# A change to a kernel

A Trainium2 kernel in raw Bass. Each change is traced through the code before it is run; then its result is given, and at the end why.

## The inputs

From the reference program:

~~~python
D_MODEL = 1024
BATCH = 1
SEQ = 256
DEPTH = 2
MEM_LEN = 256
HEAD_DIM = 64
N_SELF_HEADS = 12
N_KV_HEADS_SWA = 3
N_CROSS_HEADS = 4
SWA_WINDOW = 128
BLOCK = 128
ROPE_THETA = 10000.0
D_FF = 3584
N_EXPERTS = 8
TOP_K = 2
RMS_EPS = 1e-6
N_MIXERS = 2
MAX_START = 4096
SELF_W = N_SELF_HEADS * HEAD_DIM
KV_W_SWA = N_KV_HEADS_SWA * HEAD_DIM
CROSS_W = N_CROSS_HEADS * HEAD_DIM
IN_W_SWA = SELF_W + 2 * KV_W_SWA + CROSS_W
IN_W_SB = 3 * SELF_W + CROSS_W
MIX_W = SELF_W + CROSS_W
kernel_name = "hybrid_swa_stickbreak_memx_moe"
_drawn_inputs = setup_inputs
def setup_inputs(seed: int = 0) -> dict:
    key = jax.random.key(seed)
    ks = jax.random.split(key, 32)
    f32 = jnp.float32
    def nrm(k, shape, fan_in):
        return jax.random.normal(k, shape, f32) * (fan_in ** -0.5)
    def gain(k):
        return 1.0 + 0.05 * jax.random.normal(k, (D_MODEL,), f32)
    x = jax.random.normal(ks[0], (BATCH, SEQ, D_MODEL), f32)
    mem = jax.random.normal(ks[1], (BATCH, MEM_LEN, D_MODEL), f32)
    start = jax.random.randint(ks[2], (BATCH, 1), 0, MAX_START, dtype=jnp.int32)
    positions = start + jnp.arange(SEQ, dtype=jnp.int32)[None, :]
    return {
        "x": x,
        "mem": mem,
        "positions": positions,
        "l0_attn_pre_g": gain(ks[3]),
        "l0_mem_g": gain(ks[4]),
        "l0_w_in": nrm(ks[5], (D_MODEL, IN_W_SWA), D_MODEL),
        "l0_w_mem_kv": nrm(ks[6], (D_MODEL, 2 * CROSS_W), D_MODEL),
        "l0_sinks": 0.5 * jax.random.normal(ks[7], (N_SELF_HEADS,), f32),
        "l0_w_out": nrm(ks[8], (MIX_W, D_MODEL), MIX_W),
        "l0_attn_post_g": gain(ks[9]),
        "l0_ffn_pre_g": gain(ks[10]),
        "l0_w_gate": nrm(ks[11], (D_MODEL, D_FF), D_MODEL),
        "l0_w_up": nrm(ks[12], (D_MODEL, D_FF), D_MODEL),
        "l0_w_down": nrm(ks[13], (D_FF, D_MODEL), D_FF),
        "l0_ffn_post_g": gain(ks[14]),
        "l1_attn_pre_g": gain(ks[15]),
        "l1_mem_g": gain(ks[16]),
        "l1_w_in": nrm(ks[17], (D_MODEL, IN_W_SB), D_MODEL),
        "l1_w_mem_kv": nrm(ks[18], (D_MODEL, 2 * CROSS_W), D_MODEL),
        "l1_w_out": nrm(ks[19], (MIX_W, D_MODEL), MIX_W),
        "l1_attn_post_g": gain(ks[20]),
        "l1_ffn_pre_g": gain(ks[21]),
        "l1_w_router": nrm(ks[22], (D_MODEL, N_EXPERTS), D_MODEL),
        "l1_w_gate": nrm(ks[23], (N_EXPERTS, D_MODEL, D_FF), D_MODEL),
        "l1_w_up": nrm(ks[24], (N_EXPERTS, D_MODEL, D_FF), D_MODEL),
        "l1_w_down": nrm(ks[25], (N_EXPERTS, D_FF, D_MODEL), D_FF),
        "l1_ffn_post_g": gain(ks[26]),
    }
def setup_inputs(seed=0):
    import zlib
    import numpy as np
    out = dict(_drawn_inputs(seed))
    spreads = {}
    factors = {'l1_mem_g': 8.0}
    for name, (base, spread) in spreads.items():
        noise = np.random.default_rng([zlib.crc32(name.encode()), seed]).standard_normal(out[name].shape)
        drawn = base * np.exp(spread * noise) if base else spread * noise
        out[name] = __import__('jax').numpy.asarray(drawn.astype(out[name].dtype))
    for name, factor in factors.items():
        out[name] = (out[name] * factor).astype(out[name].dtype)
    return out
~~~

## The kernel

This version passes the check below. Parts that the changes do not touch are left out, as marked.

~~~python
from contextlib import ExitStack
import concourse.bass as bass
from concourse import mybir
P = 128
D = 1024
KD = D // P
S = 256
NT = S // P
HD = 64
NH = 12
NKV = 3
NC = 4
# ... lines 13 to 15 left out
FB = 512
NB = FF // FB
CB = FB // P
# ... lines 19 to 24 left out
EPS = 1e-6
# ... lines 26 to 39 left out
ACT = mybir.ActivationFunctionType
AX = mybir.AxisListType
F32 = mybir.dt.float32
F32R = mybir.dt.float32r
BF16 = mybir.dt.bfloat16
I32 = mybir.dt.int32
U32 = mybir.dt.uint32
NORMS = ["l0_mem_g", "l0_attn_pre_g", "l0_attn_post_g", "l0_ffn_pre_g", "l1_mem_g", "l0_ffn_post_g",
         "l1_attn_pre_g", "l1_attn_post_g", "l1_ffn_pre_g", "l1_ffn_post_g"]
# ... lines 49 to 55 stand in the diff
PAIR_COUNT = {p: n + 1 for n, p in enumerate(PAIRS)}
PAIR_BEFORE = {p: PAIRS[n - 2] for n, p in enumerate(PAIRS) if n >= 2}
MIX1 = (6, 4)
TURN = (1, 1, 4, 4, 4, 4, 0, 7)
USED_TURN = 27
class Banks:
    def __init__(self, filled, drained):
        self.filled, self.drained = filled, drained
        self.count = [0] * len(filled)
        self.at = {}
    def fill(self, label, bank, j=0):
        n = self.count[bank]
        self.count[bank] += 1
        self.at[label] = (bank, n + 1)
        return self.drained[bank], n + j * TURN[bank]
    def full(self, label, j=0):
        bank, n = self.at[label]
        return self.filled[bank], n + j * TURN[bank]
    def empty(self, label, j=0):
        bank, n = self.at[label]
        return self.drained[bank], n + j * TURN[bank]
    def full_sem(self, label):
        return self.filled[self.at[label][0]]
    def empty_sem(self, label):
        return self.drained[self.at[label][0]]
def trunk(nc, t):
    with ExitStack() as ctx:
        def sb(name, shape, dt=F32):
            return ctx.enter_context(nc.sbuf_tensor(name, shape, dt))
        def sem(name):
            return ctx.enter_context(nc.semaphore(name))
# ... lines 87 to 93 left out
        hres = sb("hres", [P, NT, D])
        memb = sb("memb", [P, NT, D])
        xn = sb("xn", [P, NT, D])
        reg_a = sb("reg_a", [P, 2 * D])
        reg_b = sb("reg_b", [P, 2 * D])
        mixT = sb("mixT", [P, KD, S])
        gains = sb("gains", [P, NG, D])
# ... lines 101 to 109 left out
        before = work[:, P:2 * P]
# ... lines 111 to 118 left out
        mhalf = sb("mhalf", [P, 1])
        halfpi = sb("halfpi", [P, 1])
        ssq = sb("ssq", [P, len(NORMS), NT])
        rstd = sb("rstd", [P, len(NORMS), NT])
# ... lines 123 to 159 left out
        psum = ctx.enter_context(nc.psum_tensor("psum", [P, 8, 512], F32))
        memT = reg_a[:, :].rearrange("p (k s) -> p k s", k=KD)
        xT = reg_b[:, :].rearrange("p (k s) -> p k s", k=KD)
        probs = reg_a[:, :].rearrange("p (u b h k) -> p u b h k", u=2, b=2, h=2)
        probsT0 = reg_b[:, :].rearrange("p (u b h k q) -> p u b h k q", u=2, b=2, h=2, k=2)
        probsT1 = xn[:, :, :].rearrange("p u (b h k q) -> p u b h k q", b=2, h=2, k=2)
        rope_q = reg_a[:, 0:1024].rearrange("p (u c) -> p u c", u=2)
        rope_a = reg_a[:, 1024:1536]
        rope_b = reg_a[:, 1536:2048]
        soft = memb[:, :, :].rearrange("p t d -> p (t d)")[:, 0:1536].rearrange("p (u b c) -> p u b c", u=2, b=2)
        stick = xn[:, :, :].rearrange("p t d -> p (t d)")[:, 0:1536].rearrange("p (u b c) -> p u b c", u=2, b=2)
# ... lines 171 to 174 left out
        vm = work[:, 5120:5632].rearrange("p (t c) -> p t c", t=NT)
        qcT = mixT[:, 6:8, :]
        kdup = mixT[:, 0:3, :].rearrange("p k s -> p (k s)").rearrange("p (t g u c) -> p t g u c", t=NT, g=NKV, u=2)
        act0 = work[:, 0:1024].rearrange("p (t c) -> p t c", t=2)
        hid0 = work[:, 1024:3072].rearrange("p (u t c) -> p u t c", u=2, t=NT)
        act1 = act0
        hid1 = work[:, 1024:2048].rearrange("p (u c) -> p u c", u=2)
        pick = work[:, 2560:2816].rearrange("p (t s) -> p t s", t=NT)
        x_rows = work[:, 3072:4096]
# ... lines 184 to 189 stand in the diff
        def unit(u, layer, i, tt):
            if layer == 0 and i < NKV:
                return u, layer, i, tt, qT, kT, (0, (tt + 1) * P), v, 0
            return u, layer, i, tt, qcT, kmT, (0, MEM), vm, 0
        UNITS0 = [unit(NT * i + tt, 0, i, tt) for i in range(NKV + 1) for tt in range(NT)]
        UNITS1 = [unit(len(UNITS0) + tt, 1, NKV, tt) for tt in range(NT)]
        def probsT(u):
            return (probsT0 if u < len(UNITS0) else probsT1)[:, u % 2]
        def bank(b, lo=0, hi=512):
            return psum[:, b, lo:hi]
# ... lines 200 to 208 left out
        gain_in = [sem(f"gain{i}_in") for i in range(NG)]
        consts, ident_ok = sem("consts"), sem("ident_ok")
        summed, rstd_ok, scaled, added = sem("summed"), sem("rstd_ok"), sem("scaled"), sem("added")
# ... lines 212 to 225 left out
        whole = sem("whole")
        sp_step = sem("sp_step")
        bk = Banks(filled, drained)
# ... lines 229 to 275 left out
        def _(pe):
            n_raw = [0]
            class Block:
# ... lines 279 to 283 left out
                def at(self, k, lo, hi):
                    return raw_at(self.n + k // 4, 4, self.w)[:, k % 4, lo:hi]
                def done(self, label):
                    free_after[self.n] = free_after[self.n + 1] = bk.full(label)
# ... lines 288 to 293 left out
            def turn(norm, tag, banks, tiles=range(NT), src=xn):
                for tt in tiles:
                    pe.wait_ge(scaled, NORM_COUNT[norm, tt])
                    for hf in range(2):
                        label = (tag, tt, hf)
                        begin(label, banks[2 * tt + hf])
                        for c in range(4):
                            k = 4 * hf + c
                            ins = pe.transpose(bank(banks[2 * tt + hf], c * P, (c + 1) * P),
                                               src[:, tt, k * P:(k + 1) * P], ident[:, :])
# ... lines 304 to 309 left out
            def memory_kv(layer, srcT, banks):
                w = Block()
                begin(("kmT", layer), banks[0])
                for c in range(2):
                    for k in range(KD):
                        ins = pe.matmul(bank(banks[0], c * S, (c + 1) * S), w.at(k, c * P, (c + 1) * P),
# ... lines 316 to 318 left out
                for tt in range(NT):
                    for k in range(KD):
                        ins = pe.matmul(bank(banks[1], tt * 256, (tt + 1) * 256),
                                        srcT[:, k, tt * P:(tt + 1) * P], w.at(k, 256, 512),
# ... lines 323 to 325 left out
            def rows(label, b, srcT, tt, w, lo, hi, at=0, first=True, last=True):
                if first:
                    begin(label, b)
                for k in range(KD):
                    ins = pe.matmul(bank(b, at, at + hi - lo), srcT[:, k, tt * P:(tt + 1) * P],
                                    w.at(k, lo, hi), start=(k == 0), stop=(k == KD - 1))
# ... lines 332 to 334 left out
            def turned_cols(label, b, w, los):
                begin(label, b)
                for i, lo in enumerate(los):
                    for k in range(KD):
                        ins = pe.matmul(bank(b, i * S, (i + 1) * S), w.at(k, lo, lo + P), xT[:, k, :],
# ... lines 340 to 364 left out
            def weigh(u, i, nk, val, kt0, bb=None):
# ... lines 366 to 369 left out
                for s2 in range(2):
                    for b in range(2):
                        h = (0 if i < NKV else 2 * s2 + b) * HD + (i * HD if i < NKV else 0)
                        for kt in range(nk):
                            ins = pe.matmul(psum[HD * b:HD * b + HD, bb, s2 * P:(s2 + 1) * P],
# ... lines 375 to 388 left out
            def project_out(layer, last_unit_labels):
# ... lines 390 to 392 left out
                for tt in range(NT):
                    for hf in range(2):
                        if tt == 0:
                            ws.append(Block())
                        rows(("mix", layer, tt, hf), 2 * tt + hf, mixT, tt, ws[hf], 0, FB)
                for hf in range(2):
                    ws[hf].done(("mix", layer, NT - 1, hf))
# ... lines 400 to 406 left out
            for tt in range(NT):
                rows(("qa", tt), tt, xT, tt, w, 0, 512)
            w.done(("qa", 1))
            w = Block()
            for tt in range(NT):
                rows(("qb", tt), 2 + tt, xT, tt, w, 0, 512)
            w.done(("qb", 1))
            w = Block(P)
            for tt in range(NT):
                rows(("vc", tt), 6 + tt, xT, tt, w, 0, P)
# ... lines 417 to 421 left out
            for n, (tag, tt) in enumerate([("a", 0), ("a", 1), ("b", 0), ("b", 1)]):
# ... lines 423 to 425 left out
                b = bk.at[label][0]
# ... lines 427 to 449 left out
            def gate_up(kind, b, tt):
# ... lines 451 to 453 left out
                for half in range(2):
# ... lines 455 to 457 left out
                    for c in range(4):
                        k = 4 * half + c
                        x = [y[:, k, tt * P:(tt + 1) * P] for y in (x_hi, x_lo)]
                        ins = thrice(bank(bk.at[label][0]), x, [y[:, c, :] for y in w], k == 0, k == KD - 1)
# ... lines 462 to 466 left out
                if tt == NT - 1:
                    cut_free[m] = bk.full(label)
# ... lines 469 to 475 left out
            def down(b, tt):
                if b == 0:
                    for hf in range(2):
                        begin(("y0", tt, hf), 2 * tt + hf)
                pe.wait_ge(*bk.empty(("h0T", b, tt)))
                for half in range(2):
# ... lines 482 to 484 left out
                    for hf in range(2):
# ... lines 486 to 490 left out
                        if b == NB - 1 and half == 1:
                            end(ins, ("y0", tt, hf))
                    if tt == NT - 1:
                        if b == NB - 1 and half == 1:
                            cut_free[m] = bk.full(("y0", tt, 1))
# ... lines 496 to 519 left out
            turn(MEM1, "mem1T", (4, 5, 6, 4), src=memb)
# ... lines 521 to 526 left out
            for c in range(2):
                for k in range(KD):
                    ins = pe.matmul(bank(4, c * S, (c + 1) * S), w.at(k, c * P, (c + 1) * P), memT[:, k, :],
# ... lines 530 to 533 left out
            for tt in range(NT):
                if tt == 1:
                    turn(PRE1, "x1T", (0, 1, 2, 3), [1])
                for k in range(KD):
                    ins = pe.matmul(bank(5, tt * 256, (tt + 1) * 256), memT[:, k, tt * P:(tt + 1) * P],
                                    w.at(k, 256, 512), start=(k == 0), stop=(k == KD - 1))
# ... lines 540 to 542 left out
            class HeadBlock:
# ... lines 544 to 547 left out
                def at(self, k, lo, hi):
                    return raw_at(self.n, KD, 256)[:, k, lo:hi]
                def done(self):
                    free_after[self.n] = bk.full(self.label)
# ... lines 552 to 577 left out
            def stick_weigh(p, bb):
                pe.wait_ge(stick_b, PAIR_COUNT[p])
                begin(("os", p), bb)
                for b in range(2):
                    h = (2 * p + b) * HD
                    o = psum[HD * b:HD * b + HD, bb, :]
# ... lines 584 to 588 left out
            def drained_all(*labels):
                for label in labels:
                    pe.wait_ge(*bk.empty(label))
            w = Block()
            for tt in range(NT):
                rows(("v1b", tt), 6 + tt, xT, tt, w, 0, 256)
# ... lines 595 to 607 left out
            for tt in range(NT):
                rows(("v1a", tt), 6 + tt, xT, tt, w, 0, 512)
# ... lines 610 to 634 left out
            def mix_part(tt, ks, last):
                for hf in range(2):
                    label = ("mix", 1, tt, hf)
# ... lines 638 to 640 left out
                    for k in ks:
                        ins = pe.matmul(bank(b), mixT[:, k, tt * P:(tt + 1) * P], wo[hf].at(k, 0, FB),
# ... lines 643 to 659 left out
            for tt in range(NT):
                turn(FPRE1, "f1T", (2, 3, 6, 7), [tt])
                turned("f1T", tt)
                for k in range(KD):
                    ins = pe.matmul(bank(0, tt * NE, (tt + 1) * NE), xT[:, k, tt * P:(tt + 1) * P],
# ... lines 665 to 674 left out
            def gather(labels, waits):
                for hf in range(2):
                    s, n = waits[hf]
                    pe.wait_ge(s, n)
                    for c in range(4):
                        k = 4 * hf + c
                        for tt in range(NT):
                            ins = pe.matmul(bank(4 + hf, c * P, (c + 1) * P), xn[:, tt, k * P:(k + 1) * P],
                                            pick[:, tt, :], start=(tt == 0), stop=(tt == NT - 1))
                    end(ins, labels[hf])
# ... lines 685 to 771 left out
        @block.scalar
        def _(act):
            links = [0]
            def link(ins):
                links[0] += 1
                ins.then_inc(act_chain, 1)
                act.wait_ge(act_chain, links[0])
            def copy(label, out, src, scale=None):
                act.wait_ge(*bk.full(label))
# ... lines 781 to 787 stand in the diff
                    copy(label, dst[:, 0:4, tt * P:(tt + 1) * P],
                         bank(bk.at[label][0]).rearrange("p (c s) -> p c s", c=4))
            def exps(u, i, layer, nk):
                act.wait_ge(max_ok, u + 1)
                for b in range(2):
                    for s2 in range(2):
                        x = probs[:, u % 2, b, s2, 0:nk * P]
                        ins = act.activation(x, x, ACT.Exp, bias=nmax[:, u, 2 * s2 + b:2 * s2 + b + 1],
                                             accum_out=psum_e[:, u, 2 * s2 + b:2 * s2 + b + 1])
# ... lines 797 to 802 left out
            def mixed(u, i, tt):
                copy(("o", u), mixT[:, 2 * i:2 * i + 2, tt * P:(tt + 1) * P],
                     bank(bk.at["o", u][0], 0, 256).rearrange("p (c s) -> p c s", c=2))
# ... lines 806 to 816 left out
            def raise_part(label, out, src, j=0):
                act.wait_ge(*bk.full(label, j))
                act.activation(out, src, ACT.Copy).then_inc(part_hi, 1)
# ... lines 820 to 827 left out
            for tt in range(NT):
                act.wait_ge(mem_in[tt], 16)
                square_sum(MEM0, tt, xn[:, tt, :], memb[:, tt, :])
            drain_turned("mem0T", memT)
            for tt in range(NT):
                act.wait_ge(x_in[tt], 16)
                act.wait_ge(*bk.full(("mem0T", tt, 1)))
                square_sum(PRE0, tt, xn[:, tt, :], hres[:, tt, :])
            copy(("kmT", 0), kmT, bank(6).rearrange("p (c s) -> p c s", c=2))
            copy(("vm", 0), vm, bank(7).rearrange("p (c s) -> p c s", c=2))
            drain_turned("x0T", xT)
# ... lines 839 to 841 left out
            act.activation(rope_s[:, 3, :, :], rope_s[:, 1, :, :], ACT.Sin, scale=-1.0,
# ... lines 843 to 846 left out
            for tag in "ab":
                for tt in range(NT):
                    label = ("qT", tag, tt)
                    n = 4 if tag == "a" else 2
                    copy(label, qT[:, 0:4, tt * P:(tt + 1) * P] if tag == "a" else
                         qT[:, 4:6, tt * P:(tt + 1) * P],
                         bank(bk.at[label][0], 0, n * P).rearrange("p (c s) -> p c s", c=n))
            attend(UNITS0)
            def post_norm(norm, tt, labels, out):
                for hf in range(2):
                    act.wait_ge(*bk.full(labels + (tt, hf)))
                at = bk.at[labels + (tt, 0)][0]
                square_sum(norm, tt, out[:, tt, :], psum[:, at:at + 2, :].rearrange("p a b -> p (a b)"))
            def pre_norm(norm, tt, n_added):
                act.wait_ge(added, n_added + tt + 1)
                square_sum(norm, tt, xn[:, tt, :], hres[:, tt, :])
            def raise_f0(tt):
                for hf in range(2):
# ... lines 865 to 875 stand in the diff
            raise_f0(1)
            for tt in range(NT):
                act.wait_ge(*bk.full(("f0T", tt, 1)))
                square_sum(MEM1, tt, xn[:, tt, :], memb[:, tt, :])
            for i, (kind, b, half) in enumerate(pieces):
                tt = half
                if kind == "g":
                    label = ("g0", b, tt)
                    act.wait_ge(*bk.full(label))
                    if b >= 1:
                        act.wait_ge(*bk.empty(("u0", b - 1, tt)))
                    act.activation(act0[:, tt, :], bank(bk.at[label][0]), ACT.Silu)\
                        .then_inc(bk.empty_sem(label), 1)
                if (kind == "g" and b >= 1) or (kind, b) == ("d", NB - 2):
                    hb = b - 1 if kind == "g" else NB - 1
                    raise_part(("h0T", hb, tt), h_hi[:, tt, :], bank(7))
                if (kind, b, half) == ("d", NB - 1, 0):
# ... lines 893 to 902 stand in the diff
            copy(("vm", 1), vm, bank(5).rearrange("p (c s) -> p c s", c=2))
            def queries(g):
                copy(("q", g), qT[:, 2 * g:2 * g + 2, :], bank(6).rearrange("p (c s) -> p c s", c=2), SCALE)
            def log_terms(p):
                for b in range(2):
                    act.wait_ge(*bk.full(("z", p, b)))
                x = soft[:, p % 2, :, :]
                if p in PAIR_BEFORE:
                    act.wait_ge(*bk.full(("zc", PAIR_BEFORE[p], 1)))
                link(act.activation(x, psum[:, 2 * (p % 2):2 * (p % 2) + 2, 0:384], ACT.Abs))
                link(act.activation(x, x, ACT.Exp, scale=-1.0))
                act.activation(x, x, ACT.Ln, bias=1.0).then_inc(soft_a, 1)
            def stick_exp(p):
                for b in range(2):
                    act.wait_ge(*bk.full(("zc", p, b)))
                if p in PAIR_BEFORE:
                    act.wait_ge(*bk.full(("os", PAIR_BEFORE[p])))
# ... lines 920 to 922 left out
            def stick_out(p):
                copy(("os", p), mixT[:, p, :], bank(bk.at["os", p][0], 0, 256))
# ... lines 925 to 952 left out
            stick_out(2)
            stick_out(3)
            def cut_high1(j, m):
                i = m - CUT
                free = None
                if i >= 0:
                    last = job_free[i]
                    free = bk.full(last, j) if isinstance(last, tuple) else (used, last + USED_TURN * j)
# ... lines 961 to 973 stand in the diff
                raise_part(label, picked_hi[:, 4 * hf:4 * hf + 4, :],
                           bank(4 + hf).rearrange("p (k s) -> p k s", k=4), j)
            for hf in range(2):
                gathered(("pre-gather", hf), hf)
            act.wait_ge(tables_ok, 1)
            n_jobs = act.value_load(job_i[0:1, 3:4], min_val=NE, max_val=MAX_JOBS)
            with act.Fori(0, n_jobs) as j:
                def full(label):
                    act.wait_ge(*bk.full(label, j))
                for i, (kind, b, half) in enumerate(pieces):
                    if (kind, half) == ("g", 1):
                        full(("g", b))
                        act.activation(act1[:, b % 2, :], bank(bk.at["g", b][0]), ACT.Silu)\
# ... lines 987 to 992 left out
                        for hf in range(2):
                            gathered(("gather", hf), hf, j)
                    if i == NPC - 1:
                        act.wait_ge(table_ok, 1)
                        act.wait_ge(moved, 16 * j + TABLED)
                        full(("y", 0))
                        act.activation(y_sb[:, 0:512], bank(0), ACT.Copy, scale=gate_of[:, bass.ds(j, 1)])\
                            .then_inc(bk.empty_sem(("y", 0)), 1)
# ... lines 1001 to 1007 stand in the diff
            def link(ins):
                links[0] += 1
                ins.then_inc(dve_chain, 1)
                dve.wait_ge(dve_chain, links[0])
            def copy(label, out, src, scale=None):
                dve.wait_ge(*bk.full(label))
# ... lines 1014 to 1023 stand in the diff
                dve.wait_ge(scaled, NORM_COUNT[norm, tt])
            def drain_turned(tag, dst, tiles=range(NT)):
                for tt in tiles:
# ... lines 1027 to 1038 stand in the diff
                for b in range(2):
                    dve.wait_ge(*bk.full(("s", u, b)))
                if u >= 2 and u != UNITS1[0][0] and u != UNITS1[1][0]:
                    for b in range(2):
                        dve.wait_ge(*bk.full(("pT", u - 2, b)))
                K = nk * P
                mask = band[:, 2 * P - K:2 * P]
                for b in range(2):
                    x = probs[:, u % 2, b, :, 0:K]
                    src = bank(2 * (u % 2) + b, 0, 2 * K).rearrange("p (h k) -> p h k", h=2)
                    if layer == 0 and i < NKV:
                        ins = dve.scalar_tensor_tensor(out=x, in0=src, scalar=SCALE,
                                                       in1=mask.unsqueeze(1).to_broadcast((P, 2, K)),
                                                       op0=ALU.mult, op1=ALU.add)
                    else:
                        ins = dve.tensor_scalar(x, src, SCALE, None, ALU.mult)
# ... lines 1055 to 1060 left out
                if layer == 0 and i < NKV:
                    link(dve.scalar_tensor_tensor(out=nmax[:, u, :], in0=nmax[:, u, :], scalar=-1.0,
                                                  in1=nsinks[:, 4 * i:4 * i + 4], op0=ALU.mult, op1=ALU.min))
                    dve.tensor_tensor(esink[:, u, :], nmax[:, u, :], sinks[:, 4 * i:4 * i + 4], ALU.add)\
                        .then_inc(max_ok, 1)
                else:
                    dve.tensor_scalar(nmax[:, u, :], nmax[:, u, :], -1.0, None, ALU.mult).then_inc(max_ok, 1)
            def normalise(u, layer, i, nk):
                dve.wait_ge(exp_ok, u + 1)
                if layer == 0 and i < NKV:
                    link(dve.tensor_tensor(psum_e[:, u, :], psum_e[:, u, :], esink[:, u, :], ALU.add))
                link(dve.reciprocal(recip[:, u, :], psum_e[:, u, :]))
                for b in range(2):
                    x = probs[:, u % 2, b, :, 0:nk * P]
                    ins = dve.tensor_tensor(x, x, recip[:, u, b:4:2].unsqueeze(2).to_broadcast((P, 2, nk * P)),
                                            ALU.mult)
# ... lines 1077 to 1093 left out
            def lower_part(label, out, src, high, j=None):
                n_part[0] += 1
                dve.wait_ge(part_hi, n_part[0] if j is None else n_part[0] + 9 * j)
                dve.tensor_tensor(out, src, high.bitcast(F32), ALU.subtract).then_inc(bk.empty_sem(label), 1)
# ... lines 1098 to 1101 left out
            for tt in range(NT):
                scale_rows(MEM0, tt, xn[:, tt, :], memb[:, tt, :])
            drain_turned("mem0T", memT)
            for tt in range(NT):
                pre_norm(PRE0, tt, hres)
            drain_turned("x0T", xT)
# ... lines 1108 to 1110 left out
            dve.tensor_scalar(nsinks[:, :], sinks[:, :], -1.0, None, ALU.mult)
            for tt in range(NT):
                ins = dve.tensor_scalar(rope_s[:, 0, tt, :], invf[:, :], pos_f[:, tt:tt + 1], None, ALU.mult)
            link(ins)
            a, n = rope_s[:, 0, :, :], rope_s[:, 1, :, :]
            link(dve.tensor_scalar(n, a, 1.0 / TWO_PI, ROUND, ALU.mult, ALU.add))
            link(dve.tensor_scalar(n, n, -ROUND, None, ALU.add))
            for part in (TP1, TP2, TP3):
                link(dve.scalar_tensor_tensor(out=a, in0=n, scalar=-part, in1=a, op0=ALU.mult, op1=ALU.add))
            link(dve.tensor_scalar(a, a, 3.1415925, -3.1415925, ALU.min, ALU.max))
            link(dve.tensor_scalar(n, a, -1.0, None, ALU.mult))
# ... lines 1122 to 1126 left out
            dve.tensor_scalar(sin2[:, :, 0:H2], rope_s[:, 2, :, :], -1.0, None, ALU.mult)
            link(dve.tensor_copy(sin2[:, :, H2:HD], rope_s[:, 2, :, :]))
            for n, (tag, tt) in enumerate([("a", 0), ("a", 1), ("b", 0), ("b", 1)]):
                label = ("q" + tag, tt)
                nh = 8 if tag == "a" else 7
                bb = bk.at[label][0]
# ... lines 1133 to 1135 left out
                dve.wait_ge(*bk.full(label))
                dve.tensor_tensor(ra, x, cos2[:, tt, :].unsqueeze(1).to_broadcast((P, nh, HD)), ALU.mult)
                dve.tensor_tensor(rb[:, :, 0:H2], x[:, :, H2:HD],
                                  sin2[:, tt, 0:H2].unsqueeze(1).to_broadcast((P, nh, H2)), ALU.mult)
                ins = dve.tensor_tensor(rb[:, :, H2:HD], x[:, :, 0:H2],
                                        sin2[:, tt, H2:HD].unsqueeze(1).to_broadcast((P, nh, H2)), ALU.mult)
# ... lines 1142 to 1145 left out
                if n >= 2:
                    dve.wait_ge(*bk.full(("qT", "a", n - 2)))
                nq = 8 if tag == "a" else 4
                ins = dve.tensor_tensor(rope_q[:, n % 2, 0:nq * HD], rope_a[:, 0:nq * HD],
                                        rope_b[:, 0:nq * HD], ALU.add)
                if tag == "b":
                    for dup in range(2):
                        ins = dve.tensor_tensor(kdup[:, tt, :, dup, :], ra[:, 4:7, :], rb[:, 4:7, :], ALU.add)
# ... lines 1154 to 1159 left out
            def lower_f0(tt):
                for hf in range(2):
                    label = ("f0T", tt, hf)
                    part = (slice(None), slice(4 * hf, 4 * hf + 4), slice(tt * P, (tt + 1) * P))
                    lower_part(label, x_lo[part], bank(bk.at[label][0]).rearrange("p (c s) -> p c s", c=4),
                               x_hi[part])
            post_norm(POST0, 0, ("mix", 0), xn)
            pre_norm(FPRE0, 0, hres)
            cut_rest(0, FFN0, 1)
            cut_rest(1, FFN0 + 1, 2)
            post_norm(POST0, 1, ("mix", 0), xn)
            lower_f0(0)
            pre_norm(FPRE0, 1, hres)
            cut_rest(2, FFN0 + 2, 3)
            lower_f0(1)
            for tt in range(NT):
                scale_rows(MEM1, tt, memb[:, tt, :], memb[:, tt, :])
            for i, (kind, b, half) in enumerate(pieces):
# ... lines 1178 to 1181 left out
                if (kind, b, half) == ("d", NB - 1, 0):
                    drain_turned("mem1T", memT)
                if kind == "u":
                    label = ("u0", b, tt)
                    dve.wait_ge(*bk.empty(("g0", b, tt)))
                    dve.wait_ge(*bk.full(label))
                    dve.tensor_tensor(hid0[:, b % 2, tt, :].rearrange("p (c q) -> p q c", c=CB),
                                      act0[:, tt, :].rearrange("p (q c) -> p q c", c=CB),
                                      bank(bk.at[label][0]).rearrange("p (q c) -> p q c", c=CB),
                                      ALU.mult).then_inc(bk.empty_sem(label), 1)
                if i + CUT < NPC:
                    cut_rest(i + CUT, FFN0 + i + CUT, i + CUT + 1)
            temp = mixT[:, :, :].rearrange("p (t a) s -> p t (a s)", t=NT)
            post_norm(FPOST0, 0, ("y0",), temp)
            pre_norm(PRE1, 0, hres)
            post_norm(FPOST0, 1, ("y0",), temp)
            pre_norm(PRE1, 1, hres)
            drain_turned("x1T", xT)
            def keys_in(g):
                copy(("k", g), kT[:, 2 * g:2 * g + 2, :], bank(7).rearrange("p (c s) -> p c s", c=2))
            def softplus(p):
                x = soft[:, p % 2, :, :]
                dve.wait_ge(soft_a, PAIR_COUNT[p])
                for b in range(2):
                    dve.scalar_tensor_tensor(out=x[:, b, :], in0=bank(2 * (p % 2) + b, 0, 384), scalar=0.0,
                                             in1=x[:, b, :], op0=ALU.max, op1=ALU.add)\
# ... lines 1208 to 1235 left out
            softplus(1)
            stick_clear(0)
            stick_clear(1)
            keys_in(1)
            softplus(2)
            softplus(3)
            stick_clear(2)
            stick_clear(3)
# ... lines 1244 to 1255 stand in the diff
            dve.wait_ge(*bk.empty(("logits",)))
            for tt in range(NT):
                ins = dve.max(top_v[:, tt, :], logits[:, tt, :])
            link(ins)
            for tt in range(NT):
                dve.max_index(top_i[:, tt, :], top_v[:, tt, :], logits[:, tt, :])
            dve.tensor_tensor(gate2[:, :, 0:1], top_v[:, :, 1:2], top_v[:, :, 0:1], ALU.subtract)\
                .then_inc(gap_ok, 1)
# ... lines 1264 to 1270 left out
            dve.tensor_tensor(chosen_b[:, :, :], mask2[:, :, 0, :], mask2[:, :, 1, :], ALU.add)\
                .then_inc(chosen_ok, 1)
            link(dve.tensor_tensor(chosen[:, :, :], mask2[:, :, 0, :], mask2[:, :, 1, :], ALU.add))
            dve.wait_ge(*bk.full(("rank",)))
            dve.tensor_copy(over[:, 0, :], bank(5, 2 * NE, 3 * NE))
            dve.scalar_tensor_tensor(out=rank[:, :, :], in0=bank(5, 0, NT * NE).rearrange("p (t e) -> p t e", t=NT),
                                     scalar=1.0, in1=chosen[:, :, :], op0=ALU.add, op1=ALU.mult)\
                .then_inc(bk.empty_sem(("rank",)), 1)
            dve.wait_ge(*bk.empty(("rank",)))
            link(dve.tensor_scalar(slot_of[:, :, :], rank[:, :, :], -1.0, None, ALU.add))
# ... lines 1281 to 1284 left out
            link(dve.tensor_tensor_scan(over[:, 2, :], ones[:, 0:NE], over[:, 1, :], 0.0, ALU.mult, ALU.add))
            for o in range(3):
                ins = dve.scalar_tensor_tensor(out=over_sel[:, o, :], in0=over[:, 2, :], scalar=float(o + 1),
                                               in1=over[:, 1, :], op0=ALU.is_equal, op1=ALU.mult)
            link(ins)
            for o in range(3):
                link(dve.scalar_tensor_tensor(out=junk8[:, 0:NE], in0=iota_s[:, 0:NE], scalar=1.0,
                                              in1=over_sel[:, o, :], op0=ALU.mult, op1=ALU.mult,
                                              accum_out=job_f[:, o:o + 1]))
            link(dve.tensor_scalar(job_f[:, 3:4], over[:, 2, NE - 1:NE], float(NE), None, ALU.add))
# ... lines 1295 to 1302 left out
            link(dve.tensor_scalar(gate2[:, :, 2:3], gate2[:, :, 1:2], 1.0, None, ALU.add))
            link(dve.reciprocal(gate2[:, :, 2:3], gate2[:, :, 2:3]))
            link(dve.tensor_tensor(gate2[:, :, 3:4], gate2[:, :, 1:2], gate2[:, :, 2:3], ALU.mult))
            dve.tensor_copy(entry[:, :, :, 2:3].bitcast(F32), gate2[:, :, 2:4].unsqueeze(3))
            link(dve.tensor_scalar(expert_at[:, :], iota_s[:, 0:NE], float(CAP), None, ALU.mult))
            link(dve.scalar_tensor_tensor(out=moved_by[:, :], in0=over[:, 2, :], scalar=float(CAP),
                                          in1=expert_at[:, :], op0=ALU.mult, op1=ALU.subtract))
            link(dve.tensor_scalar(moved_by[:, :], moved_by[:, :], float((NE - 2) * CAP), None, ALU.add))
            for tt in range(NT):
                ins = dve.scalar_tensor_tensor(out=second[:, tt, :], in0=slot_of[:, tt, :], scalar=float(CAP),
                                               in1=moved_by[:, :], op0=ALU.is_ge, op1=ALU.mult)
            link(ins)
            for tt in range(NT):
                ins = dve.tensor_tensor(slot_of[:, tt, :], slot_of[:, tt, :], expert_at[:, :], ALU.add)
            link(ins)
            link(dve.tensor_tensor(slot_of[:, :, :], slot_of[:, :, :], second[:, :, :], ALU.add))
            for tt in range(NT):
                for c in range(2):
                    link(dve.scalar_tensor_tensor(out=junk8[:, 0:NE], in0=slot_of[:, tt, :], scalar=1.0,
                                                  in1=mask2[:, tt, c, :], op0=ALU.mult, op1=ALU.mult,
                                                  accum_out=row_f[:, tt, c:c + 1]))
# ... lines 1324 to 1326 left out
            with dve.Fori(0, n_jobs) as j:
                def full(label):
                    dve.wait_ge(*bk.full(label, j))
                for i, (kind, b, half) in enumerate(pieces):
                    if (kind, half) == ("g", 1) and b >= 1:
                        lower_part(("T", b - 1), h_lo[:, (b - 1) % 2, :], bank(7), h_hi[:, (b - 1) % 2, :], j)
                    if (kind, half) == ("u", 1):
                        dve.wait_ge(*bk.empty(("g", b), j))
                        full(("u", b))
                        dve.tensor_tensor(hid1[:, b % 2, :].rearrange("p (c q) -> p q c", c=CB),
                                          act1[:, b % 2, :].rearrange("p (q c) -> p q c", c=CB),
                                          bank(bk.at["u", b][0]).rearrange("p (q c) -> p q c", c=CB),
                                          ALU.mult).then_inc(bk.empty_sem(("u", b)), 1)
# ... lines 1340 to 1343 left out
                            gathered(("gather", hf), hf, j)
                    if i == NPC - 1:
                        dve.wait_ge(table_ok, 1)
                        dve.wait_ge(moved, 16 * j + TABLED)
                        full(("y", 1))
                        dve.tensor_scalar(y_sb[:, 512:1024], bank(1), gate_of[:, bass.ds(j, 1)], None, ALU.mult)\
                            .then_inc(bk.empty_sem(("y", 1)), 1)
                    cut_rest(i + CUT, i + CUT, NPC * j + (NPC + i + CUT + 1))
            for tt in range(NT):
# ... lines 1353 to 1360 stand in the diff
            def link(ins):
                links[0] += 1
                ins.then_inc(pool_chain, 1)
                pool.wait_ge(pool_chain, links[0])
            def load_gain(n):
                g = t[NORMS[n]].rearrange("(a d) -> a d", a=1).to_broadcast((P, D))
                pool.dma_start(gains[:, n % NG, :], g).then_inc(gain_in[n % NG], 16)
            for n in range(NG):
                load_gain(n)
            def where(m, lo, cmp, fill, step, ch):
                x = m[:, lo:lo + P]
                return pool.affine_select(out=x, in_=x, compare_op=cmp, fill=fill, base=0, pattern=[[step, P]],
                                          channel_multiplier=ch)
# ... lines 1374 to 1381 stand in the diff
            for tt in range(NT):
                inverse_rms(MEM0, tt)
            for m, val in ((upper_neg, 0.0), (ones_neg, -1.0), (ones, 1.0), (before, 0.0),
                           (band, 0.0), (clamp, 0.0), (halfpi, TWO_PI / 4)):
                pool.memset(m[:, :], val)
            for i in range(HD // 2):
                pool.memset(invf[:, i:i + 1], THETA ** (-2.0 * i / HD))
            link(pool.iota(iota_i, pattern=[[1, P]], base=0, channel_multiplier=0))
            pool.tensor_copy(iota_s[:, :], iota_i)
# ... lines 1391 to 1407 left out
            def expert_rows():
# ... lines 1409 to 1425 left out
                with pool.Fori(0, n_jobs) as j:
                    pool.wait_ge(*bk.full(("gather", 1), j - 1))
                    pool.tensor_copy(take_i[:, :], token_of[:, bass.ds(j + 1, 1)]).then_inc(index_ok, 1)
                    pool.wait_ge(index_ok, 2 * j + 1)
                    pool.tensor_tensor(idle[:, 0:1], mhalf[:, :], mhalf[:, :], ALU.add)
# ... lines 1431 to 1438 left out
                    pool.tensor_tensor(idle[:, 1:2], mhalf[:, :], mhalf[:, :], ALU.add)
# ... lines 1440 to 1442 left out
            for norm, tt in NORM_ORDER:
                if norm != MEM0:
                    inverse_rms(norm, tt)
                if tt == NT - 1 and norm + NG < len(NORMS):
                    pool.wait_ge(scaled, NORM_COUNT[norm, tt])
                    load_gain(norm + NG)
                if norm == FPRE1:
                    pool.wait_ge(scaled, NORM_COUNT[norm, tt])
                    pool.dma_start(xs[tt * P:(tt + 1) * P, :], xn[:, tt, :]).then_inc(rows_out, 16)
                if (norm, tt) == (FPRE1, NT - 1):
                    expert_rows()
        @block.sync
        def _(sp):
            for tt in range(NT):
                sp.dma_start(memb[:, tt, :], t["mem"][0, tt * P:(tt + 1) * P, :]).then_inc(mem_in[tt], 16)
            for tt in range(NT):
                sp.dma_start(hres[:, tt, :], t["x"][0, tt * P:(tt + 1) * P, :]).then_inc(x_in[tt], 16)
# ... lines 1460 to 1464 left out
            def load(n, src):
                _, c, w = src.shape
                sp.dma_start(raw_at(n, c, w), src).then_inc(raw_full[n % RAW], 16)
            for m in range(NPC):
                free_after[FFN0 + m] = (lo_ok, m + 1)
            for n, src in enumerate(loads):
                if n >= RAW:
                    sp.wait_ge(*free_after[n - RAW])
                load(n, src)
            def expert_load(e, m, free):
# ... lines 1475 to 1478 left out
                if kind == "d":
                    w = t["l1_w_down"][bass.ds(e, 1), b * FB:(b + 1) * FB, :]
                    src = w.rearrange("e (p c) n -> p (e c) n", c=CB)[:, 2 * half:2 * half + 2, :]
                else:
                    w = t["l1_w_gate" if kind == "g" else "l1_w_up"]
                    src = w[bass.ds(e, 1), 4 * half * P:4 * (half + 1) * P, b * FB:(b + 1) * FB]\
                        .rearrange("e (k p) n -> p (e k) n", p=P)
                load(m, src)
# ... lines 1487 to 1507 left out
            for tt in range(NT):
                for c, part in enumerate((part0, part1)):
                    sp.dma_start(part[:, tt, :], ys[c * S + tt * P:c * S + (tt + 1) * P, :]).then_inc(parts_in[tt], 16)
            for tt in range(NT):
                sp.wait_ge(added, 6 + tt + 1)
                sp.dma_start(t["out"][0, tt * P:(tt + 1) * P, :], hres[:, tt, :]).then_inc(stored, 16)
# ... lines 1514 to 1518 left out
def kernel(**inputs):
# ... lines 1520 to 1528 left out
    t["out"] = nc.dram_tensor("out", (1, S, D), F32, kind="ExternalOutput").ap()
# ... lines 1530 to 1532 left out
~~~

## The check

Each version is built for the chip and then run in the instruction-level simulator with its race detector on. The run must end, and the outputs must be finite and agree with the reference within bounds. A version can fail by a data race, a semaphore race, a deadlock, NaN or inf, wrong values, a read of memory that it has not written, or a refusal by the build. The simulator fills memory that was never written with NaN and refuses most reads of bytes that still belong to an earlier tile.

## Change 1, to the kernel above

~~~diff
--- before.py
+++ after.py
@@ -49,7 +49,7 @@
 MEM0, PRE0, POST0, FPRE0, MEM1, FPOST0, PRE1, POST1, FPRE1, FPOST1 = range(len(NORMS))
 NORM_ORDER = [(MEM0, 0), (MEM0, 1), (PRE0, 0), (PRE0, 1), (POST0, 0), (FPRE0, 0), (POST0, 1), (FPRE0, 1),
               (MEM1, 0), (MEM1, 1), (FPOST0, 0), (PRE1, 0), (FPOST0, 1), (PRE1, 1),
-              (POST1, 0), (FPRE1, 0), (POST1, 1), (FPRE1, 1), (FPOST1, 0), (FPOST1, 1)]
+              (POST1, 0), (POST1, 1), (FPRE1, 0), (FPRE1, 1), (FPOST1, 0), (FPOST1, 1)]
 NORM_COUNT = {x: n + 1 for n, x in enumerate(NORM_ORDER)}
 NG = 2
 PAIRS = (4, 5, 0, 1, 2, 3)
@@ -184,6 +184,7 @@
         picked_hi, picked_lo = x_hi[:, :, 0:CAP], x_lo[:, :, 0:CAP]
         y_sb = work[:, 4096:5120]
         part0, part1 = xn, memb
+        spare = reg_a[:, :].rearrange("p (t d) -> p t d", t=NT)
         xs = nc.dram_tensor("xs", (S, D), F32, kind="Internal").ap()
         ys = nc.dram_tensor("ys", (SLOTS + P, D), F32, kind="Internal").ap()
         table = nc.dram_tensor("table", (NJ * P, 4), I32, kind="Internal").ap()
@@ -781,7 +782,8 @@
                 act.activation(out, src, ACT.Copy, scale=1.0 if scale is None else scale)\
                     .then_inc(bk.empty_sem(label), 1)
             def square_sum(norm, tt, out, src):
-                act.activation(out, src, ACT.Square, accum_out=ssq[:, norm, tt:tt + 1]).then_inc(summed, 1)
+                act.activation(out, src, ACT.Square, scale=D ** -0.5, accum_out=ssq[:, norm, tt:tt + 1])\
+                    .then_inc(summed, 1)
             def drain_turned(tag, dst, tiles=range(NT)):
                 for tt in tiles:
                     label = (tag, tt, 0)
@@ -865,11 +867,11 @@
                     label = ("f0T", tt, hf)
                     raise_part(label, x_hi[:, 4 * hf:4 * hf + 4, tt * P:(tt + 1) * P],
                                bank(bk.at[label][0]).rearrange("p (c s) -> p c s", c=4))
-            post_norm(POST0, 0, ("mix", 0), xn)
+            post_norm(POST0, 0, ("mix", 0), spare)
             pre_norm(FPRE0, 0, 0)
             cut_high0(0)
             cut_high0(1)
-            post_norm(POST0, 1, ("mix", 0), xn)
+            post_norm(POST0, 1, ("mix", 0), spare)
             raise_f0(0)
             pre_norm(FPRE0, 1, 0)
             cut_high0(2)
@@ -893,10 +895,9 @@
                     drain_turned("mem1T", memT)
                 if i + CUT < NPC:
                     cut_high0(i + CUT)
-            temp = mixT[:, :, :].rearrange("p (t a) s -> p t (a s)", t=NT)
-            post_norm(FPOST0, 0, ("y0",), temp)
+            post_norm(FPOST0, 0, ("y0",), xn)
             pre_norm(PRE1, 0, 2)
-            post_norm(FPOST0, 1, ("y0",), temp)
+            post_norm(FPOST0, 1, ("y0",), xn)
             pre_norm(PRE1, 1, 2)
             copy(("kmT", 1), kmT, bank(4).rearrange("p (c s) -> p c s", c=2))
             drain_turned("x1T", xT)
@@ -961,13 +962,13 @@
                 cut_high(m, m, (16 * NPC // RAW) * j + 16 * (PRE // RAW + m // RAW + 1), free)
             cut_high1(0, 0)
             cut_high1(0, 1)
-            post_norm(POST1, 0, ("mix", 1), xn)
+            post_norm(POST1, 0, ("mix", 1), spare)
+            post_norm(POST1, 1, ("mix", 1), spare)
             pre_norm(FPRE1, 0, 4)
-            post_norm(POST1, 1, ("mix", 1), xn)
+            pre_norm(FPRE1, 1, 4)
             drain_turned("f1T", xT, [0])
+            drain_turned("f1T", xT, [1])
             cut_high1(0, 2)
-            pre_norm(FPRE1, 1, 4)
-            drain_turned("f1T", xT, [1])
             act.wait_ge(gap_ok, 1)
             act.activation(gate2[:, :, 1:2], gate2[:, :, 0:1], ACT.Exp).then_inc(gexp_ok, 1)
             def gathered(label, hf, j=0):
@@ -1001,7 +1002,7 @@
                     cut_high1(j, i + CUT)
             for tt in range(NT):
                 act.wait_ge(whole, tt + 1)
-                square_sum(FPOST1, tt, part1[:, tt, :], part0[:, tt, :])
+                square_sum(FPOST1, tt, spare[:, tt, :], part0[:, tt, :])
         @block.vector
         def _(dve):
             links = [0]
@@ -1014,10 +1015,14 @@
                 ins = dve.tensor_copy(out, src) if scale is None else \
                     dve.tensor_scalar(out, src, scale, None, ALU.mult)
                 ins.then_inc(bk.empty_sem(label), 1)
-            def scale_rows(norm, tt, out, src, labels=()):
+            def inverse_rms(norm, tt):
+                dve.wait_ge(rstd_ok, NORM_COUNT[norm, tt])
+            def gain_here(norm, tt):
                 if tt == 0:
                     dve.wait_ge(gain_in[norm % NG], 16 * (norm // NG + 1))
-                dve.wait_ge(rstd_ok, NORM_COUNT[norm, tt])
+            def scale_rows(norm, tt, out, src):
+                gain_here(norm, tt)
+                inverse_rms(norm, tt)
                 ins = dve.scalar_tensor_tensor(out=out, in0=src, scalar=rstd[:, norm, tt:tt + 1],
                                                in1=gains[:, norm % NG, :], op0=ALU.mult, op1=ALU.mult)
                 ins.then_inc(scaled, 1)
@@ -1027,12 +1032,20 @@
                     label = (tag, tt, 1)
                     copy(label, dst[:, 4:8, tt * P:(tt + 1) * P],
                          bank(bk.at[label][0]).rearrange("p (c s) -> p c s", c=4))
+            def add_normed(norm, tt, out, src):
+                dve.tensor_tensor(out[:, tt, :], src, gains[:, norm % NG, :], ALU.mult).then_inc(scaled, 1)
+                dve.wait_ge(scaled, NORM_COUNT[norm, tt])
+                inverse_rms(norm, tt)
+                dve.scalar_tensor_tensor(out=hres[:, tt, :], in0=out[:, tt, :], scalar=rstd[:, norm, tt:tt + 1],
+                                         in1=hres[:, tt, :], op0=ALU.mult, op1=ALU.add).then_inc(added, 1)
             def post_norm(norm, tt, labels, out):
                 at = bk.at[labels + (tt, 0)][0]
-                scale_rows(norm, tt, out[:, tt, :], psum[:, at:at + 2, :].rearrange("p a b -> p (a b)"))
+                gain_here(norm, tt)
+                for hf in range(2):
+                    dve.wait_ge(*bk.full(labels + (tt, hf)))
+                add_normed(norm, tt, out, psum[:, at:at + 2, :].rearrange("p a b -> p (a b)"))
                 for hf in range(2):
                     dve.sem_inc(bk.empty_sem(labels + (tt, hf)), 1)
-                dve.tensor_tensor(hres[:, tt, :], hres[:, tt, :], out[:, tt, :], ALU.add).then_inc(added, 1)
             def pre_norm(norm, tt, src):
                 scale_rows(norm, tt, xn[:, tt, :], src[:, tt, :])
             def row_max(u, layer, i, tt, nk):
@@ -1244,12 +1257,12 @@
             cut_rest(0, 0, NPC + 1)
             cut_rest(1, 1, NPC + 2)
             post_norm(POST1, 0, ("mix", 1), xn)
+            post_norm(POST1, 1, ("mix", 1), xn)
             pre_norm(FPRE1, 0, hres)
-            post_norm(POST1, 1, ("mix", 1), xn)
+            pre_norm(FPRE1, 1, hres)
             drain_turned("f1T", xT, [0])
+            drain_turned("f1T", xT, [1])
             cut_rest(2, 2, NPC + 3)
-            pre_norm(FPRE1, 1, hres)
-            drain_turned("f1T", xT, [1])
             dve.wait_ge(*bk.full(("logits",)))
             dve.tensor_copy(logits[:, :, :], bank(0, 0, NT * NE).rearrange("p (t e) -> p t e", t=NT))\
                 .then_inc(bk.empty_sem(("logits",)), 1)
@@ -1353,8 +1366,9 @@
                 dve.wait_ge(parts_in[tt], 32)
                 dve.tensor_tensor(part0[:, tt, :], part0[:, tt, :], part1[:, tt, :], ALU.add).then_inc(whole, 1)
             for tt in range(NT):
-                scale_rows(FPOST1, tt, part1[:, tt, :], part0[:, tt, :])
-                dve.tensor_tensor(hres[:, tt, :], hres[:, tt, :], part1[:, tt, :], ALU.add).then_inc(added, 1)
+                gain_here(FPOST1, tt)
+                dve.wait_ge(whole, tt + 1)
+                add_normed(FPOST1, tt, part1, part0[:, tt, :])
         @block.gpsimd
         def _(pool):
             links = [0]
@@ -1374,8 +1388,8 @@
             def inverse_rms(norm, tt):
                 x = rstd[:, norm, tt:tt + 1]
                 pool.wait_ge(summed, NORM_COUNT[norm, tt])
-                link(pool.tensor_scalar(x, ssq[:, norm, tt:tt + 1], 1.0 / D, EPS, ALU.mult, ALU.add))
-                pool.tensor_tensor(x, x, mhalf[:, 0:1], ALU.pow).then_inc(rstd_ok, 1)
+                pool.scalar_tensor_tensor(out=x, in0=ssq[:, norm, tt:tt + 1], scalar=EPS, in1=mhalf[:, 0:1],
+                                          op0=ALU.add, op1=ALU.pow).then_inc(rstd_ok, 1)
             pool.memset(mhalf[:, :], -0.5)
             link(pool.memset(ident[:, :], 0.0))
             where(ident, 0, ALU.not_equal, 1.0, -1, 1).then_inc(ident_ok, 1)
~~~

### Trace

1. The hunks in order.
 - `NORM_ORDER`: POST1 tile 1 moves ahead of FPRE1 tile 0, so `NORM_COUNT` changes for those two.
 - `spare`: a [P, NT, D] view of `reg_a`.
 - `square_sum`: gains `scale=D ** -0.5`.
 - Scalar POST0: square output goes to `spare` instead of `xn`.
 - Scalar FPOST0: output to `xn` instead of the `mixT` view.
 - Scalar POST1/FPRE1: reordered, POST1's output to `spare`; `cut_high1(0, 2)` moves later.
 - Scalar FPOST1: output to `spare`.
 - Vector `scale_rows` is split into `gain_here` and `inverse_rms`.
 - New `add_normed`; `post_norm` now waits `bk.full` itself and reads two PSUM banks.
 - Vector POST1/FPRE1 reordered like Scalar; FPOST1 goes through `add_normed`.
 - Pool `inverse_rms`: two instructions become one `scalar_tensor_tensor`.

2. Counts. NORM_COUNT is now POST1,0 = 15, POST1,1 = 16, FPRE1,0 = 17, FPRE1,1 = 18, FPOST1 = 19 and 20. Scalar's squares run POST1 0, POST1 1, FPRE1 0, FPRE1 1, so `summed` matches. Vector's `scaled` increments follow the same sequence, and Pool walks `NORM_ORDER` itself. `added`: POST0 gives 1, 2; FPOST0 3, 4; POST1 5, 6. `pre_norm(FPRE1, 0, 4)` waits 5 and tile 1 waits 6; the store waits 7 and 8. All are met.

3. Could the reorder deadlock? Vector does POST1 0, POST1 1, FPRE1 0, FPRE1 1, then drains f1T 0. Pool gives rstd 15 and 16, then 17, waits `scaled` 17, starts the `xs` DMA, then gives 18. Scalar reaches FPRE1 1 before any f1T drain, so nothing it needs stands behind the drains. PE's `turn(FPRE1, ..., [1])` comes after tile 0 and uses banks 6, 7. `MIX1 = (6, 4)` suggests that these held mix tile 0; Vector's `sem_inc` for it precedes. No cycle in the printed lines.

4. Gains. After POST1 tile 1 Pool waits `scaled` 16 and loads gain 9 into slot 1. Slot 1's last reader is the product `out = src * gains`, whose completion is that increment. FPRE1 uses slot 0, loaded after PRE1. Closed by `pool.wait_ge(scaled, NORM_COUNT[norm, tt])`.

5. Scale arithmetic. 1024 ** -0.5 = 0.03125, and the Trainium skill (ScalarE: Activation LUTs) gives `func(scale * in + bias)`. So the sum is sum(x²)/1024, the mean, and Pool adds EPS and raises to -0.5. Multiplying by gain first and rstd later gives the same product up to rounding. Values stand.

6. Pool's merged instruction. Operands are `ssq`, `mhalf` and `rstd`, all SBUF [P, 1]; no PSUM. `ALU.pow` with `mhalf` was already a Pool operand. Whether this form is accepted on Pool is not stated by the Trainium skill; nothing printed shows a refusal. Is `mhalf` written in time? `pool.memset(mhalf[:, :], -0.5)` is followed by `link(pool.memset(ident...))`, which waits on Pool's own chain before the first use. The dropped `link` ordered only the removed intermediate value.

7. `spare` against `probs`. `probs[:, u % 2]` covers columns 0:1024 or 1024:2048 of `reg_a`, as does `spare[:, tt]`. Layer 0's last units are 6 (tile 0) and 7 (tile 1); layer 1's are 8 and 9. Could tile 0's square run while unit 9's probabilities are still needed? `mix` tile 0 needs only unit 8 from that pair, but unit 9 lives in columns 1024:2048, and spare tile 0 is columns 0:1024. Tile 1 waits for mix tile 1. Closed by `act.wait_ge(*bk.full(labels + (tt, hf)))`.

8. `spare` against `memT`. Vector writes `memT[:, 4:8]`, which is spare tile 1, for mem1T. That follows MEM1's `rstd_ok`, hence `summed` for MEM1, after POST0 tile 1's square on Scalar. Ordered. The definitions of `x_hi` and `x_lo` are left out; if `x_hi` shares `reg_a`, POST0's squares still precede `raise_f0` on Scalar, and FPOST1's wait on `whole` follows the job loop. That aliasing is not settled by the print.

9. `xn` and `mixT`. Vector's POST0 product writes `xn[:, 0]`; Scalar's FPRE0 square overwrites it only after `added` 1, which is the end of Vector's read. FPOST0: Scalar squares into `xn`, Vector multiplies into `temp`; PRE1's square waits `added`. MEM1's square of `xn` waits f0T full, so the transposes of `xn` are done. POST1: `probsT1` for unit 8 is `xn[:, 0]` and for unit 9 `xn[:, 1]`, and `stick` lies over both; each tile's write waits for its own mix, which PE ends after its last reads of them. Closed.

10. FPOST1. Scalar reads `part0` and writes `spare`; Vector reads `part0` and writes `part1`. Both only read `part0`, in SBUF, after `whole`. No conflict.

11. Vector's PSUM read. The former sequence was `dve.wait_ge(rstd_ok, NORM_COUNT[norm, tt])` and then the read of `psum[:, at:at + 2, :]`. `rstd_ok` follows Pool's wait on `summed`, which Scalar's square raises on completion. So Scalar had finished with both banks before Vector touched them. The new sequence is `gain_here`, `dve.wait_ge(*bk.full(...))` for both halves, then `dve.tensor_tensor(out[:, tt, :], src, ...)` with `src` in PSUM. `inverse_rms` comes after the product.

12. What orders Scalar's read against it? For POST0 tile 0 the banks are 0 and 1 (`2 * tt + hf`). Scalar waits the same two `full` conditions and issues `Square` over `psum[:, at:at + 2, :]`, 1024 columns on 128 partitions. Vector waits those and issues its product over the same 1024 columns. Neither waits for the other: `summed` reaches Vector only through `rstd_ok`, which is after the product. `gain_in` was loaded long before and depends on neither read. The same holds for POST0 tile 1 (banks 2, 3), for FPOST0 (`2 * tt + hf`) and for POST1.

13. Is a pair of reads harmless? As data it is: no byte changes. But the Trainium skill (PSUM) lists ScalarE read with VectorE read on one bank × quadrant as a collision, raised on every execute measured when the streams overlap, with readers getting wrong data. Do other printed lines let both engines read one bank unordered? `lower_part` waits `part_hi` after Scalar's read; `softplus` waits `soft_a` after the `Abs`; `drain_turned` splits halves by bank; the y output uses bank 0 on Scalar and bank 1 on Vector. In these printed places the engines stay apart, and no shared read is shown to be accepted.

14. Release of the banks: `dve.sem_inc(bk.empty_sem(...))` follows `add_normed`, which has waited `scaled` and `rstd_ok`, so both reads are complete before PE refills. That closes the write side but leaves step 12.

15. Weighing. Counts, reuse of `reg_a`, gains and arithmetic close. The one fault found is the unordered pair of reads of the same PSUM banks by Scalar and Vector in `post_norm`, first met at POST0 tile 0, with both engines released by the same semaphores. The check names a PSUM bank conflict among data races. The remaining doubt is whether a pair of reads is counted; lesser doubt lies with Pool's merged instruction. The forecast is a data race by bank conflict.

Verdict before the run: it fails with a data race (chance of passing: 39 in 100).

### Result

The version was refused by the build.

~~~text
ValueError: I-4907: Engine Pool is invalid for TensorScalarPtr instruction. Must be DVE. A scalar_tensor_tensor runs only on the Vector engine (DVE), and the compiler refuses the program. Use nc.vector.scalar_tensor_tensor
  line 1544, in kernel: trunk(nc, t)
  line 1372, in trunk: @block.gpsimd
  line 1397, in _: inverse_rms(MEM0, tt)
  line 1391, in inverse_rms: pool.scalar_tensor_tensor(out=x, in0=ssq[:, norm, tt:tt + 1], scalar=EPS, in1=mhalf[:, 0:1],
~~~

## Trying a fix

The message's I-4907 says that a TensorScalarPtr instruction has engine Pool and must be DVE: `scalar_tensor_tensor` is accepted only on the Vector engine. Its lines 1391 and 1397 lead to `inverse_rms(MEM0, tt)`, the first call of Pool's helper. There change 1 merged `tensor_scalar` and `tensor_tensor` into one `pool.scalar_tensor_tensor`. Step 6 weighed that form but found no refusal. A repair has to supply (ssq + EPS) ** -0.5 with forms that Pool already used in the passing kernel: a linked `tensor_scalar`, then a `tensor_tensor` with `ALU.pow`. The factor must be 1.0, since `square_sum` now supplies 1 / D. Moving the work to Vector would alter the `rstd_ok` handshake. No other printed Pool line uses `scalar_tensor_tensor`.

~~~diff
--- before.py
+++ after.py
@@ -1389,6 +1389,6 @@
                 x = rstd[:, norm, tt:tt + 1]
                 pool.wait_ge(summed, NORM_COUNT[norm, tt])
-                pool.scalar_tensor_tensor(out=x, in0=ssq[:, norm, tt:tt + 1], scalar=EPS, in1=mhalf[:, 0:1],
-                                          op0=ALU.add, op1=ALU.pow).then_inc(rstd_ok, 1)
+                link(pool.tensor_scalar(x, ssq[:, norm, tt:tt + 1], 1.0, EPS, ALU.mult, ALU.add))
+                pool.tensor_tensor(x, x, mhalf[:, 0:1], ALU.pow).then_inc(rstd_ok, 1)
             pool.memset(mhalf[:, :], -0.5)
             link(pool.memset(ident[:, :], 0.0))
~~~

Both Pool forms stood in the passing kernel, so the refusal should go. `link` orders the intermediate `rstd` value before the power, and `rstd_ok` still rises once per call. The factor 1.0 keeps the mean right. No space or count is added. The main risk is the fault that the refusal may hide: Scalar and Vector read the same PSUM banks unordered in `post_norm` (steps 11 and 12), which the race detector may or may not report. Chance of passing: 62 in 100.

The patched version failed with a data race.

~~~text
PsumBankConflict: PSUM bank conflict (core 0): Activation READ(psum) and the earlier DVE READ(psum) both use PSUM bank 0, partitions 0-31, and nothing orders them: the earlier instruction is DVE instruction #133 and engine Activation is only synchronized with DVE instructions through #132. Two engines may not access one 2048-byte PSUM bank within the same 32-partition quadrant at the same time, reads included and whether or not their bytes overlap (here partitions 0-127 on DVE and 0-127 on Activation): the bank is one single-ported RAM per partition and the hardware does not arbitrate. On trn2 the NEFF runs to completion and NRT reports TRAINIUM_NC_ERROR_TYPE_PSUM_COLLISION (NRT_EXEC_COMPLETED_WITH_ERR, code 1004), a colliding read can return corrupted data and a colliding Activation or DVE write is mostly dropped; measured for every pairing of a PE write, an Activation read or write and a DVE read or write in one block, clean across quadrants and across banks. Order the two with a semaphore wait, or put them on different banks. (neuron-cc's scheduler fences such pairs, in a pass con
~~~

### A second try, on top of the first

The run shows that the build refusal is gone; the fault it hid now shows, as steps 11 and 12 foretold. The message, cut at its end, names bank 0: an Activation read and an earlier DVE read, #133, with Activation synchronized only through #132. Likely these are `post_norm(POST0, 0, ...)` on both engines, over banks 0 and 1. Change 1 moved Vector's wait on `rstd_ok` behind the product, so both engines wait only for the same two `full` conditions. A repair can put Scalar's `Square` before the product. `summed` rises on its completion and reaches NORM_COUNT there, so Vector can wait for it directly. Placed in Vector's `post_norm`, the wait covers POST0, FPOST0 and POST1. FPOST1 reads `part0` in SBUF and needs none.

~~~diff
--- before.py
+++ after.py
@@ -1044,4 +1044,5 @@
                 for hf in range(2):
                     dve.wait_ge(*bk.full(labels + (tt, hf)))
+                dve.wait_ge(summed, NORM_COUNT[norm, tt])
                 add_normed(norm, tt, out, psum[:, at:at + 2, :].rearrange("p a b -> p (a b)"))
                 for hf in range(2):
~~~

All `summed` increments come from Scalar in `NORM_ORDER`, so the count names the right square, and later increments are ordered after the counted ones. Scalar's post-norm square itself waits on PE, a wait on `added` ahead of it needs only Vector's earlier tile, and Vector formerly waited for the square through `rstd_ok`, so no cycle appears. The product can still precede the inverse root. Bank release stays after both reads. What remains is a left-out alias of `reg_a`, or a further pair that this stop hid. Chance of passing: 84 in 100.

The patched version passed the check.

The run confirms both repairs together; no chip ran the patched version. The wait on `summed` cures the bank fault and gives up the overlap of Scalar's square with Vector's product. The two `bk.full` waits before it are now redundant. Pool's fused instruction is given up. "both engines wait only for the same two `full` conditions" omits Vector's wait on `gain_in`. "No space or count is added" is false of `pool_chain`: the restored `link` raises it once per call.

## Why change 1 failed

Two rules decide the case. The first is the build's: an operand layout or an ALU op that Pool accepts does not make the instruction form one that Pool accepts. Before the change Pool used two accepted forms.

The second is PSUM's, stated in the Trainium skill (PSUM) and applied by the race detector: two engines may not access one bank and quadrant at the same time, reads included. Before the change the chain from `summed` through Pool to `rstd_ok` stood in front of Vector's read, so a wait that looked like one for a value also kept the banks apart.

The trace in hindsight. Step 6 went wrong. It wrote that "nothing printed shows a refusal", and went on after checking memory and the ALU op only. `ALU.pow` on Pool was known from a `tensor_tensor`, a different instruction. Every other printed `scalar_tensor_tensor` is issued on `dve`. The new instruction had no Pool precedent and should have been the leading suspicion, since a build refusal precedes any race.

Steps 11 to 13 traced the second fault soundly, and the first try's run reported it once the refusal was gone. The doubt in step 15, whether a pair of reads is counted, is settled: it is. Step 15 ranked that fault first and gave the Pool instruction only "lesser doubt", so the verdict named a failure that the build did not let the version reach. Step 15 also wrote that the check names a PSUM bank conflict among data races; the check as printed lists a data race and does not mention PSUM banks, though the simulator counts the conflict as one.

To carry over. When a change fuses instructions on Pool, check that the fused instruction itself is allowed there, apart from its operands and ALU ops; a `scalar_tensor_tensor` is refused on Pool by the build. When a change moves a wait behind a PSUM access, check whether the wait kept another engine's read or write of the same bank and quadrant apart from it.
